# A change to a kernel

A Trainium2 kernel in raw Bass for eight cores. Each change is traced through the code before it is run; then its result is given, and at the end why.

## The inputs

From the reference program:

~~~python
D_MODEL = 2048
BATCH = 4
SEQ = 2048
DEPTH = 2
DEC_BATCH = 128
DEC_SEQ = 1
PAST_LEN = 16384
PAGE_SIZE = 128
HEAD_DIM = 128
POOL_WIDTH = D_MODEL // 4
POOL_WINDOWS = (2, 4, 8, 16)
POOL_GW = POOL_WIDTH // len(POOL_WINDOWS)
POOL_BUF = max(POOL_WINDOWS) - 1
CONV_WIDTH = (D_MODEL - POOL_WIDTH) // 2
CONF_K = 31
SC_WIDTH = D_MODEL - POOL_WIDTH - CONV_WIDTH
SC_K = 3
FFN_K = 3
D_FF = ((8 * D_MODEL // 3 + 255) // 256) * 256
PLE_DIM = 256
IN_COLS = POOL_WIDTH + 2 * CONV_WIDTH + 3 * SC_WIDTH
EPS = 1e-6
kernel_name = "hybrid_pool_conformer_shortconv_decoder_step"
def setup_inputs(seed: int = 0) -> dict:
    key = jax.random.key(seed)
    ks = jax.random.split(key, 32)
    f = jnp.float32
    nrm = lambda k, shape, s: jax.random.normal(k, shape, f) * s
    return {
        "x_prompt": nrm(ks[0], (BATCH, SEQ, D_MODEL), 1.0),
        "x_sample": nrm(ks[1], (DEC_BATCH, DEC_SEQ, D_MODEL), 1.0),
        "p_prompt": nrm(ks[2], (DEPTH, BATCH, SEQ, PLE_DIM), 1.0),
        "p_sample": nrm(ks[3], (DEPTH, DEC_BATCH, DEC_SEQ, PLE_DIM), 1.0),
        "state_pool": nrm(ks[4], (DEPTH, DEC_BATCH, POOL_BUF, POOL_WIDTH), 1.0),
        "state_conf": nrm(ks[5], (DEPTH, DEC_BATCH, CONF_K - 1, CONV_WIDTH), 0.5),
        "state_sc": nrm(ks[6], (DEPTH, DEC_BATCH, SC_K - 1, SC_WIDTH), 0.5),
        "state_ffn": nrm(ks[7], (DEPTH, DEC_BATCH, FFN_K - 1, 2 * D_FF), 1.0),
        "norm_mix": 1.0 + nrm(ks[8], (DEPTH, D_MODEL), 0.02),
        "w_in": nrm(ks[9], (DEPTH, D_MODEL, IN_COLS), D_MODEL ** -0.5),
        "w_pool": nrm(ks[10], (DEPTH, len(POOL_WINDOWS), POOL_GW, POOL_GW), POOL_GW ** -0.5),
        "pool_scale": 1.0 + nrm(ks[11], (DEPTH, POOL_WIDTH), 0.02),
        "conf_dw": nrm(ks[12], (DEPTH, CONF_K, CONV_WIDTH), CONF_K ** -0.5),
        "conf_dw_b": nrm(ks[13], (DEPTH, CONV_WIDTH), 0.02),
        "conf_ln_g": 1.0 + nrm(ks[14], (DEPTH, CONV_WIDTH), 0.02),
        "conf_ln_b": nrm(ks[15], (DEPTH, CONV_WIDTH), 0.02),
        "conf_pw": nrm(ks[16], (DEPTH, CONV_WIDTH, CONV_WIDTH), CONV_WIDTH ** -0.5),
        "conf_pw_b": nrm(ks[17], (DEPTH, CONV_WIDTH), 0.02),
        "sc_conv": nrm(ks[18], (DEPTH, SC_K, SC_WIDTH), SC_K ** -0.5),
        "w_out": nrm(ks[19], (DEPTH, D_MODEL, D_MODEL), D_MODEL ** -0.5),
        "norm_ffn": 1.0 + nrm(ks[20], (DEPTH, D_MODEL), 0.02),
        "w_up": nrm(ks[21], (DEPTH, D_MODEL, 2 * D_FF), D_MODEL ** -0.5),
        "ffn_conv": nrm(ks[22], (DEPTH, FFN_K, 2 * D_FF), FFN_K ** -0.5),
        "w_down": nrm(ks[23], (DEPTH, D_FF, D_MODEL), D_FF ** -0.5),
        "norm_ple": 1.0 + nrm(ks[24], (DEPTH, D_MODEL), 0.02),
        "ple_gate": nrm(ks[25], (DEPTH, D_MODEL, D_MODEL), D_MODEL ** -0.5),
        "ple_proj": nrm(ks[26], (DEPTH, PLE_DIM, D_MODEL), PLE_DIM ** -0.5),
        "norm_final": 1.0 + nrm(ks[27], (D_MODEL,), 0.02),
    }
~~~

## The kernel

This version passes the check below. Parts that the changes do not touch are left out, as marked.

~~~python
import numpy as np
from contextlib import ExitStack
from dataclasses import dataclass
import concourse.bass as bass
import concourse.mybir as mybir
from concourse.bass_utils import run_bass_kernel_spmd
F32 = mybir.dt.float32
BF16 = mybir.dt.bfloat16
AF = mybir.ActivationFunctionType
ALU = mybir.AluOpType
AX = mybir.AxisListType
L = 2
# ... lines 13 to 16 left out
NS = 16
TOK = 1024
HALO = 64
PE_ = HALO + TOK
W = PE_ + NS
# ... lines 22 to 26 left out
CUTS = (0, CUT1, CUT2, W)
WB = 376
# ... lines 29 to 32 left out
JO = (3, 4, 5, 0, 1, 2)
# ... lines 34 to 40 left out
TA_O = TB_O + 2 * WB
GB_O = TA_O + 2 * WB
D4_O = GB_O + W
# ... lines 44 to 47 left out
LNR_O = GB_O + W // 2
# ... lines 49 to 52 left out
HIN_O = ACC_O + 6 * (WB - 12)
# ... lines 54 to 70 left out
    def up(self, *event, by=1):
        self.n += by
        assert event not in self.seen, (self.name, event)
        self.seen[event] = self.n
        return self.handle, by
    def note(self, *event):
        self.seen[event] = self.n
    def at(self, *event):
        return self, self.known[event] if self.known is not None else 1
# ... lines 80 to 82 left out
    def wait_ge(self, signal, value):
        if self.passed.get(signal.name, 0) < value:
            self.e.wait_ge(signal.handle, value)
            self.passed[signal.name] = value
class Banks:
# ... lines 88 to 90 left out
    def take(self, key):
# ... lines 92 to 94 left out
        old, self.held[i] = self.held[i], key
        return i, old
# ... lines 97 to 105 left out
class Squares:
# ... lines 107 to 113 left out
    def sq(self, U, m, b, n):
        o = self.o + self.index[m, b] % self.nsq * (WB // 2)
        return U[:, o:o + WB // 2].bitcast(BF16)[:, 0:n]
# ... lines 117 to 119 left out
    def acc(self, U, b, n):
        o = self.o + self.nsq * WB // 2 + b * WB
        return U[:, o:o + n]
    def half(self, U, i, b, n):
        o = self.o + self.nsq * WB // 2 + 3 * WB + (2 * b + i) * (WB // 2)
        return U[:, o:o + WB // 2].bitcast(BF16)[:, 0:n]
# ... lines 126 to 143 left out
TILES = weight_tiles()
# ... lines 145 to 148 left out
SEMS = ["filled", "a_sq", "a_rstd", "a_gate", "a_row", "a_conv", "a_ln", "a_cat", "a_sc", "a_tap", "a_fin", "a_warm",
        "v_set", "v_row", "v_bank", "v_gate", "v_diag", "v_conv", "v_ln", "v_cat", "v_sc", "v_pool", "v_res", "v_hist", "v_tap", "v_act",
        "v_emb", "v_norm", "g_sum",
        "s_gain", "s_cst", "s_hist", "s_hp0", "s_hp1", "s_hs", "s_hf", "s_fo0", "s_fo1", "s_ns", "s_old", "s_wpl", "s_ptb", "s_ptw", "s_y0", "s_y1"]
SEMS += [f"s_rep{i}" for i in range(4)] + [f"s_hx{i}" for i in range(12)] + [f"s_w{i}" for i in range(NWB)]
def build_program(known):
# ... lines 155 to 157 left out
    xT = dt_in("xT", [128, KC * W])
    pT = dt_in("pT", [L, 128, 2, W])
# ... lines 160 to 172 left out
    yT = dt_out("yT", [128, KC * W])
# ... lines 174 to 179 left out
    with ExitStack() as es:
        sb = lambda n, shp, dt=F32: es.enter_context(nc.sbuf_tensor(n, shp, dt))
        h_t = sb("h", [128, KC * W])
        xa_t = sb("xa", [128, KC, W], BF16)
        xb_t = sb("xb", [128, KC, W], BF16)
        wb_t = sb("wb", [128, NWB, 2048], BF16)
        cst_t = sb("cstt", [128, NCST])
        rstd_t = sb("rstd", [128, W])
        ones_t = sb("ones", [128, 128], BF16)
# ... lines 189 to 191 left out
        U_t = sb("U", [128, NU])
        ps_t = es.enter_context(nc.psum_tensor("ps", [128, 8, 512], F32))
        signals = {n: Signal(n, es.enter_context(nc.semaphore(n)), known.seen[n] if known else None) for n in SEMS}
        (filled, a_sq, a_rstd, a_gate, a_row, a_conv, a_ln, a_cat, a_sc, a_tap, a_fin, a_warm,
         v_set, v_row, v_bank, v_gate, v_diag, v_conv, v_ln, v_cat, v_sc, v_pool, v_res, v_hist, v_tap, v_act,
         v_emb, v_norm, g_sum,
# ... lines 198 to 205 left out
        def span(s, b):
            return ((s, CUT1), (CUT1, CUT2), (CUT2, W))[b]
# ... lines 208 to 211 left out
        def cb(l, b):
            return span(32 * l + 30, b)
        def fb(l, b):
            return span(32 * l + 32, b)
        def cs(name, i0, n=1):
            return cst_t[:, COFF[name] + i0:COFF[name] + i0 + n]
        def Uf(o, n):
            return U_t[:, o:o + n]
        def Ub(o, n):
            return U_t[:, o:o + (n + 1) // 2].bitcast(BF16)[:, 0:n]
        def hv(t, k, n, lo, hi):
            b = 0 if lo < CUT1 else 1 if lo < CUT2 else 2
            c, w = CUTS[b], CUTS[b + 1] - CUTS[b]
            return t[:, KC * c + k * w:KC * c + (k + n) * w].rearrange("p (k w) -> p k w", k=n)[:, :, lo - c:hi - c]
        def h1(k, lo, hi):
            return hv(h_t, k, 1, lo, hi)[:, 0, :]
        def bank_of(key):
            return ps_t[:, banks.of(key), :]
        sq0 = lambda k, n: Ub(k * (WB // 2), n)
        tb = lambda i, n: Uf(TB_O + i * WB, n)
        ta = lambda i, n: Uf(TA_O + i * WB, n)
        Gb = lambda i: Ub(GB_O + i * (W // 2), W)
        sil_v = Ub(0, 6 * W).rearrange("p (j w) -> p j w", j=6)
        d4_v = Ub(D4_O, 1024)
# ... lines 236 to 241 stand in the diff
        psm = lambda i: Uf(i * (W - 30), W - 30)
        u_v = Uf(2 * (W - 30), W)
        pt_v = Uf(LNR_O, 16)
        ph_v = lambda i: Uf(LNR_O + 16 + i * 240, 240)
        acc_v = lambda i, a, n: Uf(ACC_O + (2 * i + a) * (WB - 12), n)
        acc2 = lambda i: Uf(ACC_O + 2 * i * (WB - 12), 2 * (WB - 12)).rearrange("p (a w) -> p a w", a=2)
        hin_v = Uf(HIN_O, 512)
        hcon = lambda i: Uf(HIN_O + 512 + i * 256, 256)
        fst = lambda i: Uf(HIN_O + 1024 + i * 288, 288)
        ptw_v = Ub(0, 2 * D).rearrange("p (k m) -> p k m", k=2)
        ptb_v = Ub(D, 2 * W).rearrange("p (k w) -> p k w", k=2)
        gs = lambda i, n: Uf(GS_O + i * (WB - 12), n)
        pg = lambda i, n: Uf(GS_O + (2 + i) * (WB - 12), n)
        rep = lambda l, i: CT[l][:, 12 * i:12 * i + 4, :]
        def conv_v(l):
            return CT[l][:, 4:16, :].rearrange("p k w -> p (k w)").bitcast(F32).rearrange("p (j w) -> p j w", j=6)
        def catv(l, k, lo, hi):
            if PHYS[k] is None:
                return Ub(SC0_O, W - 30)[:, lo - 32 * l - 30:hi - 32 * l - 30]
            return CT[l][:, PHYS[k], lo:hi]
        def row(l, what, k, b):
            if what == "x" and l or what == "p" and (k + b) % 2 == 0:
                return a_row.at(l, what, k, b)
            return v_row.at(l, what, k, b)
# ... lines 266 to 275 left out
        sums = lambda l, what: {"n": sums_n, "p": sums_p, "e": sums_x if l == 0 else sums_y}[what]
# ... lines 277 to 291 left out
        def conv_at(l, j, b):
            at = {(2, 2): 0, (3, 0): 1, (3, 2): 2} if l == 0 else {(1, 2): 0, (2, 2): 1, (3, 2): 2}
            return at.get((j, b), j - 1 if j > 3 and b == 2 else None)
# ... lines 295 to 298 left out
        def _(e):
            p = Lane(e)
            number = iter(range(len(TILES)))
            def weights(i):
                _, _, nt, _, nk = TILES[i]
                p.wait_ge(*s_w[i % NWB].at(i))
                return wb_t[:, i % NWB, 0:nt * nk * 128].rearrange("p (t k m) -> p t k m", t=nt, k=nk)
            def bank(key):
                i, old = banks.take(key)
                if old is not None:
                    p.wait_ge(*banks.free(old, signals))
                return ps_t[:, i, :]
            def chain(out, ks, lhs, rhs, first=True, key=None):
                for k in ks:
                    ins = e.matmul(out, lhsT=lhs(k), rhs=rhs(k), start=first and k == ks[0], stop=key is not None and k == ks[-1])
                if key is not None:
                    ins.then_inc(*filled.up(*key))
            def product(l, what, key, i, lo, hi, b, o=0, fresh=False):
                out, w = bank(key)[:, o:o + hi - lo], weights(i)
                step = 2 if fresh else KC
                for k in range(0, KC, step):
                    if fresh:
                        p.wait_ge(*row(l, what, k, b))
                        p.wait_ge(*row(l, what, k + 1, b))
                    chain(out, range(k, k + step), lambda c: w[:, 0, c, :], lambda c: XT[l][:, c, lo:hi],
                          k == 0, key if k + step == KC else None)
            def ones(l, what, b, s, o, hi_lo, part=None):
                n = hi_lo
                key = (l, "ss", what, b)
                direct = list(range(KC - s.nd, KC))
                out = (bank(key) if part != 1 else bank_of(key))[:, 0:n]
                if part != 1:
                    if s.split:
                        for i in range(2):
                            p.wait_ge(*g_sum.at(l, what, "half", i, b))
                            e.matmul(out, lhsT=ones_t[:], rhs=s.half(U_t, i, b, n), start=i == 0, stop=False)
                    else:
                        p.wait_ge(*g_sum.at(l, what, "acc", KC - s.nd - 1, b))
                        e.matmul(out, lhsT=onesf_t[:], rhs=s.acc(U_t, b, n), start=True, stop=False)
                todo = direct if part is None else direct[:-2] if part == 0 else direct[-2:]
                for m in todo:
                    p.wait_ge(*a_sq.at(l, what, m, b))
                    ins = e.matmul(out, lhsT=ones_t[:], rhs=s.sq(U_t, m, b, n), start=False, stop=m == KC - 1)
# ... lines 342 to 345 left out
            def first_pairs():
                ws = [next(number) for _ in range(4)]
                names = [("gb", 0), ("ga", 0), ("gb", 1), ("ga", 1)]
                def part(b, out, i, q):
# ... lines 350 to 352 left out
                    chain(out[:, 0:hi - lo], range(4 * q, 4 * q + 4), lambda k: w[:, 0, k, :], lambda k: xa_t[:, k, lo:hi], q == 0,
# ... lines 354 to 356 left out
                def squares(b, out, q):
# ... lines 358 to 360 left out
                    chain(out[:, 0:hi - lo], range(4 * q, 4 * q + 4), lambda k: ones_t[:], lambda k: sq0(k, hi - lo), q == 0, (0, "ss", "x", b) if q == 3 else None)
# ... lines 362 to 391 left out
            def conv(l, j):
                d = d4_v.rearrange("p (r c m) -> p r c m", r=8, c=4)
                rv = rep(l, ALT[j])
                for b in range(3):
                    lo, hi = cb(l, b)
                    hp = min(hi, PE_)
                    key = (l, "conv", j, b)
                    out = bank(key)
                    p.wait_ge(*v_diag.at(l, j))
                    for half in copied(l, j):
                        p.wait_ge(*half.at(l, j))
                    for r in range(8):
                        for c in range(4):
                            ins = e.matmul(out[32 * c:32 * c + 32, 0:hp - lo], lhsT=d[:, r, c, :], rhs=rv[:, c, lo - 4 * r:hp - 4 * r], start=r == 0, stop=r == 7)
                    ins.then_inc(*filled.up(*key))
            def pair(l, j):
                ws = [next(number) for _ in range(2)]
                for b in range(3):
                    lo, hi = zb(l, b)
                    for i, name in enumerate(("gb", "ga")):
                        product(l, "x", (l, name, j, b), ws[i], lo, hi, b, fresh=l == 1 and j == 0 and i == 0)
                        if b == 2:
                            filled.note("w", ws[i])
                        if l and (j, b, i) == (0, 1, 0):
                            ones(0, "e", 2, sums_x, 0, width(*fb(0, 2)))
                    if conv_at(l, j, b) is not None:
                        conv(l, conv_at(l, j, b))
            def triple(l, j, mids=None):
                ws = [next(number) for _ in range(3)]
                for b in range(3):
                    lo, hi = cb(l, b)
                    for i, (name, o) in enumerate((("sh", 2), ("sv", 2), ("sg", 0))):
                        product(l, "x", (l, name, j, b), ws[i], lo - o, hi, b)
                        if b == 2:
                            filled.note("w", ws[i])
                    if mids:
                        mids(b)
            def channels(l, what, b):
# ... lines 430 to 437 stand in the diff
                        channels(l, "var", c)
            def pointwise(l):
                for mp in range(3):
                    i = next(number)
                    for t in range(2):
                        for b in range(3):
                            lo, hi = cb(l, b)
                            key = (l, "pw", 2 * mp + t, b)
                            out, w = bank(key), weights(i)
                            p.wait_ge(*a_ln.at(l, "silu", 2, b))
                            chain(out[:, 0:hi - lo], range(6), lambda k: w[:, t, k, :], lambda k: sil_v[:, k, lo:hi], True, key)
                    filled.note("w", i)
            def pool_in(l, g):
                i = next(number)
                for b in range(3):
                    lo, hi = ub(l, b)
                    product(l, "x", (l, "u", g, b), i, lo, hi, b)
                filled.note("w", i)
            def pool_out(l, g):
                for b in range(3):
                    lo, hi = cb(l, b)
# ... lines 459 to 461 left out
                    p.wait_ge(*v_pool.at(l, "sample", g))
                    chain(out[:, 0:hi - lo], range(1), lambda k: wpl_v[:, g, :], lambda k: CT[l][:, PHYS[g], lo:hi], True, key)
# ... lines 464 to 469 left out
            def mix_out(l):
                order = list(range(4, KC)) + list(range(4))
                def one(i, m, b):
                    lo, hi = cb(l, b)
                    key = (l, "out", m, b)
                    out, w = bank(key)[:, 0:hi - lo], weights(i)
                    for n, k in enumerate(order):
# ... lines 477 to 489 left out
                for b in range(3):
                    for t in range(WTAIL):
                        one(ws[t], KC - WTAIL + t, b)
                        if b and t == 2:
                            ones(l, "n", b - 1, sums_n, 0, width(*cb(l, b - 1)))
            def up(l, q, js):
                ws = {j: [next(number) for _ in range(2)] for j in js}
                for b in range(3):
                    lo, hi = fb(l, b)
                    for j in js:
                        for a in range(2):
                            o = 2 if b and q else 0
                            product(l, "n", (l, "up", j, a, b), ws[j][a], lo if o else lo - 2, hi, b, o, fresh=not q and j == 0 and a == 0)
                            if b == 2:
                                filled.note("w", ws[j][a])
                            if (j, a, b) == (1, 0, 0):
                                ones(l, "n", 2, sums_n, 0, width(*cb(l, 2)))
            def down(l, q):
                for mp in range(KC // 2):
                    i = next(number)
                    for t in range(2):
                        for b in range(3):
# ... lines 512 to 515 left out
                            chain(out[:, 0:hi - lo], range(FGS[q]), lambda k: w[:, t, k, :], lambda k: CT[l][:, (FST[q] + k) % 16, lo:hi], True, key)
                    filled.note("w", i)
            def ffn(l):
                for q in range(len(FGS)):
# ... lines 520 to 523 left out
                    for n, j in enumerate(js):
# ... lines 525 to 529 left out
            def embed(l):
                s = sums(l, "e")
                def step(i, m, b):
# ... lines 533 to 538 left out
                    chain(out[:, 0:hi - lo], range(2), lambda k: ptw_v[:, k, m * 128:(m + 1) * 128], lambda k: ptb_v[:, k, lo:hi], True, key)
# ... lines 540 to 549 left out
                for n, b in enumerate(bs):
# ... lines 551 to 559 left out
            for l in range(L):
# ... lines 561 to 565 left out
                conv(l, 5)
                triple(l, 1, lambda b: channels(l, "mean", b))
# ... lines 568 to 583 left out
        def _(e):
# ... lines 585 to 592 left out
            def root(l, what, b, lo, hi):
                key = (l, "ss", what, b)
                a.wait_ge(*filled.at(*key))
                e.activation(out=rstd_t[:, lo:hi], in_=bank_of(key)[:, 0:hi - lo], func=AF.Ln, scale=1.0 / D, bias=EPS).then_inc(*a_rstd.up(l, what, "log", b))
                banks.freed(key, a_rstd)
                a.wait_ge(*a_rstd.at(l, what, "log", b))
                e.activation(out=rstd_t[:, lo:hi], in_=rstd_t[:, lo:hi], func=AF.Exp, scale=-0.5).then_inc(*a_rstd.up(l, what, b))
# ... lines 600 to 604 left out
            def send(l, j):
                g, rv, z = Gb(j % 2), rep(l, ALT[j]), 32 * l
                a.wait_ge(*v_gate.at(l, j, 2))
                if conv_before(j) is not None:
                    a.wait_ge(*filled.at(l, "conv", conv_before(j), 2))
# ... lines 610 to 613 left out
            def conv(l, j):
                for b in range(3):
                    lo, hi = cb(l, b)
                    hp = min(hi, PE_)
                    key = (l, "conv", j, b)
                    a.wait_ge(*filled.at(*key))
                    a.wait_ge(*s_cst.at())
                    e.activation(out=conv_v(l)[:, j, lo:hp], in_=bank_of(key)[:, 0:hp - lo], func=AF.Identity, bias=cs("cdb", l * 6 + j)).then_inc(*a_conv.up(l, j, b))
                    banks.freed(key, a_conv)
            def pair(l, j):
                for b in range(3):
                    if l and (j, b) == (0, 1):
                        root(0, "e", 2, *fb(0, 2))
                    if conv_at(l, j, b) is not None:
                        conv(l, conv_at(l, j, b))
                    sigmoid(l, j, b)
                send(l, j)
            def triple(l, j, mids=None):
                for b in range(3):
                    lo, hi = cb(l, b)
                    n = hi - lo
                    a.wait_ge(*v_sc.at(l, "v", j, b))
                    if triple_before(j, b):
                        a.wait_ge(*v_cat.at(l, "sc", *triple_before(j, b)))
                    e.activation(out=sct_c(b % 2)[:, 0:n], in_=sct_v(b % 2)[:, 2:2 + n], func=AF.Identity, scale=cs("scw", (l * 6 + j) * 3 + 2)).then_inc(*a_sc.up(l, j, b))
                    if mids:
# ... lines 640 to 645 stand in the diff
            def normed(l, b):
                if b == 0:
                    for c in range(3):
                        lo, hi = cb(l, c)
                        key = (l, "var", c)
                        a.wait_ge(*filled.at(*key))
                        e.activation(out=lnr_v(lo, hi), in_=bank_of(key)[:, 0:hi - lo], func=AF.Ln, scale=1.0 / 768, bias=EPS).then_inc(*a_ln.up(l, "log", c))
                        banks.freed(key, a_ln)
                        a.wait_ge(*a_ln.at(l, "log", c))
                        e.activation(out=lnr_v(lo, hi), in_=lnr_v(lo, hi), func=AF.Exp, scale=-0.5).then_inc(*a_ln.up(l, "rstd", c))
                lo, hi = cb(l, b)
                for j in JO:
                    a.wait_ge(*v_ln.at(l, "out", j, b))
                    e.activation(out=sil_v[:, j, lo:hi], in_=conv_v(l)[:, j, lo:hi], func=AF.Silu, scale=cs("lng", l * 6 + j), bias=cs("lnb", l * 6 + j)).then_inc(*a_ln.up(l, "silu", j, b))
            def pointwise(l):
                a.wait_ge(*a_ln.at(l, "silu", JO[-1], 2))
                for m in range(6):
                    for b in range(3):
                        lo, hi = cb(l, b)
                        key = (l, "pw", m, b)
                        a.wait_ge(*filled.at(*key))
                        e.activation(out=catv(l, 4 + m, lo, hi), in_=bank_of(key)[:, 0:hi - lo], func=AF.Identity, bias=cs("pwb", l * 6 + m)).then_inc(*a_cat.up(l, "pw", m, b))
                        banks.freed(key, a_cat)
            def pool_out(l, g):
                for b in range(3):
                    lo, hi = cb(l, b)
# ... lines 672 to 675 left out
            def square(l, what, m, b, lo, hi):
                s, n = sums(l, what), hi - lo
                if m == 0:
                    e.activation(out=s.acc(U_t, b, n), in_=h1(m, lo, hi), func=AF.Square).then_inc(*a_sq.up(l, what, m, b))
                    return
                if s.before(m, b):
                    om, ob = s.before(m, b)
                    if om < KC - s.nd:
                        a.wait_ge(*g_sum.at(l, what, "acc", om, ob))
                    else:
                        a.wait_ge(*filled.at(l, "ss", what, ob))
                e.activation(out=s.sq(U_t, m, b, n), in_=h1(m, lo, hi), func=AF.Square).then_inc(*a_sq.up(l, what, m, b))
            def mix_out(l):
                for m, b in OUT_ORDER:
                    if b and m == KC - WTAIL + 2:
                        root(l, "n", b - 1, *cb(l, b - 1))
                    a.wait_ge(*v_res.at(l, "out", m, b))
                    square(l, "n", m, b, *cb(l, b))
# ... lines 694 to 708 left out
            def silu(l, j, b, i3):
                lo, hi = fb(l, b)
                a.wait_ge(*(v_tap.at(l, j, "sample") if b == 2 else v_tap.at(l, j, 0, b)))
                e.activation(out=acc_v(i3, 0, hi - lo), in_=acc_v(i3, 0, hi - lo), func=AF.Silu).then_inc(*a_gate.up(l, "ffn", j, b))
            def ffn(l):
                behind = None
                for q in range(len(FGS)):
                    for js, b in up_steps(q):
                        for j in js:
                            if (q, j, b) == (0, 1, 0):
                                root(l, "n", 2, *cb(l, 2))
# ... lines 720 to 727 left out
            def embed(l):
# ... lines 729 to 739 left out
                for n, (m, b) in enumerate(order):
# ... lines 741 to 749 left out
                    if last and n == len(order) - 1:
                        a.wait_ge(*v_set.at("ones"))
                        e.activation(out=scr_t[:], in_=ones_t[:, 0:1], func=AF.Ln).then_inc(*a_warm.up())
# ... lines 753 to 755 left out
                if last:
                    root(l, "e", LAST[2], *fb(l, LAST[2]))
                    for i, (k, nk) in enumerate(END_ROWS):
# ... lines 759 to 762 left out
            for l in range(L):
# ... lines 764 to 782 left out
                conv(l, 5)
# ... lines 784 to 796 left out
        def _(e):
# ... lines 798 to 817 left out
                    banks.freed(key, v_bank)
            def mix(l, j, b):
                lo, hi = zb(l, b)
                n, i = hi - lo, (b + j) % 2
                v.wait_ge(*a_gate.at(l, j, b))
                v.wait_ge(*v_bank.at(l, "ga", j, b))
                if j > 1:
                    for half in copied(l, j - 2):
                        v.wait_ge(*half.at(l, j - 2))
                e.tensor_tensor(out=Gb(j % 2)[:, lo:hi], in0=ta(i, n), in1=tb(i, n), op=ALU.mult).then_inc(*v_gate.up(l, j, b))
                gated[i] = (l, j, b)
                if b == 2:
                    if l:
                        v.wait_ge(*s_ns.at(0))
                    o = PE_ - 30 - lo
                    e.tensor_tensor(out=ns_t[:, OFF_C + 46 * j:OFF_C + 46 * j + 46], in0=ta(i, n)[:, o:o + 46], in1=tb(i, n)[:, o:o + 46], op=ALU.mult).then_inc(*v_gate.up(l, j, "state"))
                    gated[i] = (l, j, "state")
            def diagonals(l, j):
                wide = cs("cd4", (l * 6 + j) * 32, 32).unsqueeze(2).broadcast_to([128, 32, 32])
                unit = cs("id4", 0, 32).unsqueeze(1).broadcast_to([128, 32, 32])
                v.wait_ge(*s_cst.at())
# ... lines 839 to 851 stand in the diff
                v.wait_ge(*s_hist.at(l, j))
                e.tensor_tensor(out=p3, in0=p3, in1=cs("cdh", o, 30).unsqueeze(1).broadcast_to([128, 16, 30]), op=ALU.mult).then_inc(*v_conv.up(l, "taps", j))
                v.wait_ge(*v_conv.at(l, "taps", j))
                e.tensor_reduce(out=r1_v, in_=p3, axis=AX.X, op=ALU.add).then_inc(*v_conv.up(l, "sum", j))
                v.wait_ge(*v_conv.at(l, "sum", j))
                v.wait_ge(*v_gate.at(l, j, "state"))
                e.scalar_tensor_tensor(out=r1_v, in0=ns_t[:, OFF_C + 46 * j + 30:OFF_C + 46 * j + 46], scalar=cs("cdh", o + 30), in1=r1_v,
                                       op0=ALU.mult, op1=ALU.add).then_inc(*v_conv.up(l, "now", j))
                v.wait_ge(*v_conv.at(l, "now", j))
                e.tensor_scalar(out=conv_v(l)[:, j, PE_:W], in0=r1_v, scalar1=cs("cdb", l * 6 + j), scalar2=None, op0=ALU.add).then_inc(*v_conv.up(l, "sample", j))
                v.wait_ge(*v_conv.at(l, "sample", j))
# ... lines 863 to 869 stand in the diff
                        diagonals(l, diag_at(l, j, b))
            def short_state(l):
                s4 = shs_v.rearrange("p (j k b) -> p j k b", j=6, k=2)
                v.wait_ge(*s_hs.at(l))
                e.tensor_tensor(out=s4, in0=s4, in1=cs("scw", l * 18, 18).rearrange("p (j k) -> p j k", j=6)[:, :, 0:2].unsqueeze(3).broadcast_to([128, 6, 2, 16]),
                                op=ALU.mult).then_inc(*v_hist.up(l, "short", 0))
                v.wait_ge(*v_hist.at(l, "short", 0))
                e.tensor_tensor(out=s4[:, :, 0, :], in0=s4[:, :, 0, :], in1=s4[:, :, 1, :], op=ALU.add).then_inc(*v_hist.up(l, "short", 1))
            def triple(l, j, mids=None):
                o = (l * 6 + j) * 3
                s4 = shs_v.rearrange("p (j k b) -> p j k b", j=6, k=2)
                for b in range(3):
                    lo, hi = cb(l, b)
                    n = hi - lo
                    npr = min(hi, PE_) - lo
                    V, cv = sct_v(b % 2), sct_c(b % 2)
                    key = (l, "sh", j, b)
                    v.wait_ge(*filled.at(*key))
                    v.wait_ge(*rstd_x(l, b))
                    v.wait_ge(*(v_cat.at(l, "sc", *((j, b - 1) if b else (j - 1, 2))) if b or j else v_gate.at(l, 5, "state")))
                    e.tensor_tensor(out=sct_h[:, 0:n + 2], in0=bank_of(key)[:, 0:n + 2], in1=rstd_t[:, lo - 2:hi], op=ALU.mult).then_inc(*v_bank.up(*key))
# ... lines 891 to 903 left out
                    for k in (1, 0):
                        if k == 0:
                            v.wait_ge(*v_sc.at(l, "tap", j, b, 1))
                        e.scalar_tensor_tensor(out=cv[:, 0:npr], in0=V[:, k:k + npr], scalar=cs("scw", o + k), in1=cv[:, 0:npr], op0=ALU.mult, op1=ALU.add).then_inc(*v_sc.up(l, "tap", j, b, k))
                    if b == 2:
                        e.tensor_copy(out=ns_t[:, OFF_S + 18 * j:OFF_S + 18 * j + 18], in_=V[:, npr:npr + 18]).then_inc(*v_sc.up(l, "state", j))
                        v.wait_ge(*v_hist.at(l, "short", 1))
                        e.tensor_tensor(out=cv[:, npr:n], in0=cv[:, npr:n], in1=s4[:, j, 0, :], op=ALU.add).then_inc(*v_sc.up(l, "sample", j))
                        v.wait_ge(*v_sc.at(l, "sample", j))
# ... lines 913 to 916 left out
            def centred(l, b):
                lo, hi = cb(l, b)
                key = (l, "mean", b)
                v.wait_ge(*filled.at(*key))
                for j in JO:
                    e.scalar_tensor_tensor(out=conv_v(l)[:, j, lo:hi], in0=bank_of(key)[:, 0:hi - lo], scalar=-1.0 / 768, in1=conv_v(l)[:, j, lo:hi],
                                           op0=ALU.mult, op1=ALU.add).then_inc(*v_ln.up(l, "mean", j, b))
                banks.freed(key, v_ln)
            def normed(l, b):
                lo, hi = cb(l, b)
                v.wait_ge(*a_ln.at(l, "rstd", 2))
                for j in JO:
                    v.wait_ge(*a_ln.at(l, "sq", j, b))
                    e.tensor_tensor(out=conv_v(l)[:, j, lo:hi], in0=conv_v(l)[:, j, lo:hi], in1=lnr_v(lo, hi), op=ALU.mult).then_inc(*v_ln.up(l, "out", j, b))
            def pointwise(l):
                for m in range(6):
                    lo = cb(l, 0)[0]
                    v.wait_ge(*a_cat.at(l, "pw", m, 0))
                    e.tensor_tensor(out=catv(l, 4 + m, lo, HALO), in0=catv(l, 4 + m, lo, HALO), in1=cs("mask", lo, HALO - lo), op=ALU.mult).then_inc(*v_cat.up(l, "mask", m))
            def pool_in(l, g):
                for b in range(3):
# ... lines 938 to 940 left out
                    if g < 3:
                        v.wait_ge(*v_pool.at(l, "sample", g + 1))
                    e.tensor_tensor(out=u_v[:, lo:hi], in0=bank_of(key)[:, 0:hi - lo], in1=rstd_t[:, lo:hi], op=ALU.mult).then_inc(*v_bank.up(*key))
                    banks.freed(key, v_bank)
            def pool_sums(l, g):
                w, z, c0 = POOLW[g], 32 * l, 32 * l + 30
                v.wait_ge(*v_bank.at(l, "u", g, 2))
                e.tensor_copy(out=ns_t[:, OFF_P + 31 * g:OFF_P + 31 * g + 31], in_=u_v[:, PE_ - 15:W]).then_inc(*v_pool.up(l, "state", g))
                src, so = u_v, 0
                for i in range(g + 1):
# ... lines 951 to 954 left out
                    e.tensor_tensor(out=dst[:, lo - 14:PE_ - 14], in0=src[:, lo - so:PE_ - so], in1=src[:, lo - sh - so:PE_ - sh - so], op=ALU.add).then_inc(*v_pool.up(l, "sum", g, i))
                    src, so = dst, 14
                d, hist = CT[l][:, PHYS[g], c0:W], ph_v(g % 2)
                v.wait_ge(*v_pool.at(l, "sum", g, g))
                e.scalar_tensor_tensor(out=d[:, 0:PE_ - c0], in0=src[:, c0 - so:PE_ - so], scalar=1.0 / w, in1=u_v[:, c0:PE_], op0=ALU.mult, op1=ALU.subtract).then_inc(*v_pool.up(l, "mean", g))
                e.tensor_tensor(out=pt_v, in0=src[:, HALO - so:HALO - so + 16], in1=cs("invc", 16 * g, 16), op=ALU.mult).then_inc(*v_pool.up(l, "few", g))
                v.wait_ge(*v_pool.at(l, "few", g))
                e.tensor_tensor(out=d[:, HALO - c0:HALO - c0 + 16], in0=pt_v, in1=u_v[:, HALO:HALO + 16], op=ALU.subtract).then_inc(*v_pool.up(l, "first", g))
                v.wait_ge(*s_hp[g % 2].at(l, g))
                v.wait_ge(*v_pool.at(l, "first", g))
                e.tensor_reduce(out=pt_v, in_=hist.rearrange("p (s b) -> p s b", b=16)[:, 16 - w:15, :].rearrange("p s b -> p b s"), axis=AX.X, op=ALU.add).then_inc(*v_pool.up(l, "hist", g))
                v.wait_ge(*v_pool.at(l, "hist", g))
                e.tensor_tensor(out=pt_v, in0=pt_v, in1=u_v[:, PE_:W], op=ALU.add).then_inc(*v_pool.up(l, "window", g))
                v.wait_ge(*v_pool.at(l, "window", g))
                e.scalar_tensor_tensor(out=d[:, PE_ - c0:W - c0], in0=pt_v, scalar=1.0 / w, in1=u_v[:, PE_:W], op0=ALU.mult, op1=ALU.subtract).then_inc(*v_pool.up(l, "sample", g))
            def add(l, key, m, b, lo, hi):
                v.wait_ge(*filled.at(*key))
                e.tensor_tensor(out=h1(m, lo, hi), in0=bank_of(key)[:, 0:hi - lo], in1=h1(m, lo, hi), op=ALU.add).then_inc(*v_res.up(*key))
                banks.freed(key, v_res)
            def norm_rows(l, b, ks):
                lo, hi = cb(l, b)
# ... lines 976 to 979 left out
            def mix_out(l):
                for m, b in OUT_ORDER:
                    add(l, (l, "out", m, b), m, b, *cb(l, b))
# ... lines 983 to 985 left out
            def ffn_hist(l, q):
# ... lines 987 to 992 left out
                if q > 1:
                    v.wait_ge(*v_tap.at(l, FST[q - 1] - 1, "sample"))
                e.tensor_tensor(out=hcon(q % 2)[:, 0:32 * nj].rearrange("p (q b) -> p q b", b=16), in0=h5[:, :, 0, :], in1=h5[:, :, 1, :], op=ALU.add).then_inc(*v_hist.up(l, "ffn", q))
            def taps(l, q, j, b, behind):
# ... lines 997 to 1000 left out
                for i in range(2):
# ... lines 1002 to 1012 left out
                    for k in (1, 0):
                        if k == 0:
                            v.wait_ge(*v_tap.at(l, j, i, b, 1))
                        ins = e.scalar_tensor_tensor(out=acc_v(i3, i, npr), in0=out[:, k:k + npr], scalar=cs("ffw", o + 3 * i + k), in1=acc_v(i3, i, npr), op0=ALU.mult, op1=ALU.add)
# ... lines 1017 to 1026 left out
                if b == 2:
# ... lines 1028 to 1030 left out
                    e.tensor_tensor(out=av[:, :, npr:n], in0=av[:, :, npr:n], in1=hcon(q % 2)[:, ho:ho + 32].rearrange("p (a b) -> p a b", a=2), op=ALU.add).then_inc(*v_tap.up(l, j, "sample"))
                return j, b, i3
            def act(l, j, b, i3):
                lo, hi = fb(l, b)
                v.wait_ge(*a_gate.at(l, "ffn", j, b))
                v.wait_ge(*(v_tap.at(l, j, "sample") if b == 2 else v_tap.at(l, j, 1, b)))
                e.tensor_tensor(out=CT[l][:, j % 16, lo:hi], in0=acc_v(i3, 0, hi - lo), in1=acc_v(i3, 1, hi - lo), op=ALU.mult).then_inc(*v_act.up(l, j, b))
            def down(l, q):
                for m, b in DOWN_ORDER:
                    lo, hi = fb(l, b)
                    add(l, (l, "down", q, m, b), m, b, lo, hi)
# ... lines 1042 to 1044 left out
            def ffn(l):
                behind, left = None, list(range(0, KC, 4))
                for q in range(len(FGS)):
                    ffn_hist(l, q)
                    for n, (js, b) in enumerate(up_steps(q)):
# ... lines 1050 to 1066 left out
            def embed(l):
                order = ple_order(l)
                def rest(n):
# ... lines 1070 to 1079 left out
                    e.tensor_tensor(out=h1(m, lo, hi), in0=pg(n % 2, w), in1=h1(m, lo, hi), op=ALU.add).then_inc(*v_emb.up(l, "h", m, b))
                for n, (m, b) in enumerate(order):
# ... lines 1082 to 1099 left out
            e.memset(ones_t[:], 1.0).then_inc(*v_set.up("ones in bfloat16"))
            e.memset(onesf_t[:], 1.0).then_inc(*v_set.up("ones"))
            for l in range(L):
# ... lines 1103 to 1107 left out
                    gate(0, 0, 0)
                    mix(0, 0, 0)
                    first_rows(1, 0)
                    gate(0, 1, 0)
                    first_rows(1, 1)
                    mix(0, 1, 0)
                    first_rows(1, 2)
                    first_rows(1, 3)
                    first_rows(2, 0)
                    gate(0, 0, 1)
                    first_rows(2, 1)
                    mix(0, 0, 1)
                    gate(0, 1, 1)
                    first_rows(2, 2)
                    mix(0, 1, 1)
                    first_rows(2, 3)
                    gate(0, 0, 2)
                    gate(0, 1, 2)
                    mix(0, 0, 2)
                    mix(0, 1, 2)
                for j in range(0 if l else 2, 6):
# ... lines 1129 to 1135 stand in the diff
                pointwise(l)
                pool_in(l, 3)
                pool_sums(l, 3)
                triple(l, 4)
                pool_in(l, 2)
                pool_sums(l, 2)
                pool_in(l, 1)
                pool_sums(l, 1)
                pool_in(l, 0)
                pool_sums(l, 0)
                triple(l, 5)
                mix_out(l)
                ffn(l)
                embed(l)
        @block.gpsimd
        def _(e):
            g = Lane(e)
            number = iter(range(len(TILES)))
            def load():
# ... lines 1155 to 1160 stand in the diff
                if i >= NWB:
# ... lines 1162 to 1167 stand in the diff
            def pool_weights(l):
                if l:
                    g.wait_ge(*filled.at(0, "ss", "p", 2))
                e.dma_start(out=wpl_v, in_=w_pool[l * 512:(l + 1) * 512, :].rearrange("(g c) d -> c g d", c=128)).then_inc(*s_wpl.up(l, by=16))
            def embedding(l):
                z = 32 * l
                g.wait_ge(*filled.at(l, "ss", "n", 2))
                e.dma_start(out=ptw_v, in_=ple_proj[l * 256:(l + 1) * 256, :].rearrange("(k p) m -> p k m", p=128)).then_inc(*s_ptw.up(l, by=16))
                e.dma_start(out=ptb_v[:, :, z:W], in_=pT[l, :, :, z:W]).then_inc(*s_ptb.up(l, by=16))
            def sum_of(l, what, m, b, n):
                s = sums(l, what)
                if m == 0 or m >= KC - s.nd:
                    return
                acc, sq = s.acc(U_t, b, n), s.sq(U_t, m, b, n)
                g.wait_ge(*a_sq.at(l, what, m, b))
                if m > 1:
                    g.wait_ge(*g_sum.at(l, what, "acc", m - 1, b))
                split = s.split and m == KC - s.nd - 1
                if split:
                    if what == "p":
                        for i in range(2):
                            g.wait_ge(*s_fo[i].at(l, 4 + i))
                    e.tensor_tensor(out=s.half(U_t, 0, b, n), in0=acc, in1=sq, op=ALU.add).then_inc(*g_sum.up(l, what, "half", 0, b))
                    g.wait_ge(*g_sum.at(l, what, "half", 0, b))
                e.tensor_tensor(out=acc, in0=acc, in1=sq, op=ALU.add).then_inc(*g_sum.up(l, what, "acc", m, b))
                if split:
                    g.wait_ge(*g_sum.at(l, what, "acc", m, b))
                    e.tensor_tensor(out=s.half(U_t, 1, b, n), in0=acc, in1=s.half(U_t, 0, b, n), op=ALU.subtract).then_inc(*g_sum.up(l, what, "half", 1, b))
            def mix_out(l):
                for m, b in OUT_ORDER:
                    lo, hi = cb(l, b)
# ... lines 1199 to 1215 left out
            def embed(l):
                order = ple_order(l)
                for n, (m, b) in enumerate(order):
# ... lines 1219 to 1235 left out
        def _(e):
            s = Lane(e)
            def send(l, j, halves):
                g, rv, z = Gb(j % 2), rep(l, ALT[j]), 32 * l
                s.wait_ge(*v_gate.at(l, j, 2))
                if conv_before(j) is not None:
                    s.wait_ge(*filled.at(l, "conv", conv_before(j), 2))
# ... lines 1243 to 1246 left out
            def conv_state(l, j):
                if j:
                    s.wait_ge(*v_conv.at(l, "sum", j - 1))
                elif l:
# ... lines 1251 to 1254 left out
            def pool_state(l, g):
                if g < 2:
                    s.wait_ge(*v_pool.at(l, "hist", g + 2))
                else:
                    s.wait_ge(*v_ln.at(l, "out", JO[-1], 2))
# ... lines 1260 to 1274 left out
            for b in range(3):
                w = CUTS[b + 1] - CUTS[b]
                for q in range(4):
                    o, n = KC * CUTS[b] + 4 * q * w, 4 * w
# ... lines 1279 to 1282 left out
            for l in range(L):
# ... lines 1284 to 1288 left out
                for j in range(1 if l else 2, 6):
                    for b in range(3):
                        c = conv_at(l, j, b)
# ... lines 1292 to 1310 left out
            for i, (k, nk) in enumerate(END_ROWS):
# ... lines 1312 to 1334 left out
def prepare_inputs(inp):
# ... lines 1336 to 1379 left out
    def cols(prompt, half, sample):
        t0 = half * TOK - HALO
        lead = prompt[t0:t0 + HALO] if half else np.zeros_like(prompt[0:HALO])
        return _fm(np.concatenate([lead, prompt[t0 + HALO:t0 + HALO + TOK], sample], 0))
    in_maps = []
    for c in range(NCORE):
        b, half = c // 2, c % 2
        sl = slice(NS * c, NS * (c + 1))
        m = dict(shared)
        xc = cols(x_prompt[b], half, x_sample[sl, 0])
        m["xT"] = np.concatenate([xc[:, :, CUTS[i]:CUTS[i + 1]].reshape(128, -1) for i in range(3)], 1)
        m["pT"] = np.stack([cols(p_prompt[l, b], half, p_sample[l, sl, 0]) for l in range(L)], 0)
# ... lines 1392 to 1397 left out
        for g, w in enumerate(POOLW):
            for i in range(16):
                invc[g, i] = 1.0 / min(w, half * TOK + i + 1)
        cc[:, COFF["invc"]:COFF["invc"] + 64] = invc.reshape(1, 64)
        cc[:, COFF["mask"]:COFF["mask"] + HALO] = float(half)
# ... lines 1403 to 1405 left out
def assemble(results):
# ... lines 1407 to 1416 left out
    for c in range(NCORE):
        r = results[c]
        b, half = c // 2, c % 2
        sl = slice(NS * c, NS * (c + 1))
        yc = np.asarray(r["yT"])
        Y = _unfm(np.concatenate([yc[:, KC * CUTS[i]:KC * CUTS[i + 1]].reshape(128, KC, -1) for i in range(3)], 2)[:, :, HALO:])
        y_prompt[b, half * TOK:(half + 1) * TOK] = Y[0:TOK]
# ... lines 1424 to 1430 left out
        for l in range(L):
# ... lines 1432 to 1434 left out
            if half == 1:
# ... lines 1436 to 1456 left out
~~~

## The check

Each version is built for the chip and then run in the instruction-level simulator with its race detector on. The run must end, and the outputs must be finite and agree with the reference within bounds. A version can fail by a data race, a semaphore race, a deadlock, NaN or inf, wrong values, a read of memory that it has not written, or a refusal by the build. The simulator fills memory that was never written with NaN and refuses most reads of bytes that still belong to an earlier tile. The race detector takes semaphore waits and drains, with what follows from them, as order. Queue order serves between TensorE's matmuls and transposes, except in the row-tile case below; on another engine it does not order a compute instruction's write after an earlier compute instruction's read, whatever the distance. It also counts as data races, when nothing orders them, two engines on one PSUM bank and 32-partition quadrant, reads included; two matmuls from different row tiles of one tiling mode into one bank and quadrant; and two Pool instructions in which different Q7 cores both read or both write the same 16 partitions, the cores being counted from each operand's start partition. A wait on an engine's compute instruction covers its earlier compute instructions. Most reads of SBUF or PSUM bytes last written under another tensor's name are refused, padding included.

## Change 1, to the kernel above

~~~diff
--- before.py
+++ after.py
@@ -236,6 +236,10 @@
         hst_v, r1_v, shs_v = Uf(HST_O, 480), Uf(R1_O, 16), Uf(SHS_O, 192)
         wpl_v = Ub(WPL_O, 512).rearrange("p (g d) -> p g d", g=4)
         lnr_v = lambda lo, hi: Uf(LNR_O + lo, hi - lo)
+        mean_acc = lambda lo, hi: Uf(3 * (W // 2) + lo, hi - lo)
+        mean_half = lambda i, lo, hi: sil_v[:, 1 + i, lo:hi]
+        var_acc = lambda b, n: Uf(LNR_O + CUTS[b], n)
+        var_half = lambda i, b, n: Ub((LNR_O + W, LNR_O + CUTS[2])[b] + i * (WB // 2), n)
         sct_h = Uf(TB_O, WB + 2)
         sct_v = lambda i: Uf(TB_O + (1 + i) * (WB + 2), WB + 2)
         sct_c = lambda i: Uf(TB_O + 3 * (WB + 2) + i * WB, WB)
@@ -430,8 +434,16 @@
                 lo, hi = cb(l, b)
                 key = (l, what, b)
                 out = bank(key)
-                p.wait_ge(*(v_conv.at(l, "cast", 5, b) if what == "mean" else a_ln.at(l, "sq", 2, b)))
-                chain(out[:, 0:hi - lo], range(6), lambda k: ones_t[:], lambda k: sil_v[:, k, lo:hi], True, key)
+                n = hi - lo
+                if what == "mean":
+                    p.wait_ge(*g_sum.at(l, "mean half", 1, b))
+                    chain(out[:, 0:n], range(2), lambda k: ones_t[:], lambda k: mean_half(k, lo, hi), True, key)
+                elif b < 2:
+                    p.wait_ge(*g_sum.at(l, "var half", 1, b))
+                    chain(out[:, 0:n], range(2), lambda k: ones_t[:], lambda k: var_half(k, b, n), True, key)
+                else:
+                    p.wait_ge(*a_ln.at(l, "sq", 2, b))
+                    chain(out[:, 0:n], range(6), lambda k: ones_t[:], lambda k: sil_v[:, k, lo:hi], True, key)
             def variances(l, b):
                 if b == 0:
                     for c in range(3):
@@ -640,6 +652,7 @@
                         mids(b)
             def centred(l, b):
                 lo, hi = cb(l, b)
+                a.wait_ge(*g_sum.at(l, "mean half", 1, 2))
                 for j in JO:
                     a.wait_ge(*v_ln.at(l, "mean", j, b))
                     e.activation(out=sil_v[:, j, lo:hi], in_=conv_v(l)[:, j, lo:hi], func=AF.Square).then_inc(*a_ln.up(l, "sq", j, b))
@@ -839,13 +852,6 @@
                 if j:
                     v.wait_ge(*filled.at(l, "conv", j - 1, 2))
                 e.tensor_tensor(out=d4_v.rearrange("p (q m) -> p q m", q=32), in0=unit, in1=wide, op=ALU.mult).then_inc(*v_diag.up(l, j))
-            def conv(l, j):
-                for b in range(3):
-                    lo, hi = cb(l, b)
-                    if b == 2:
-                        sample(l, j)
-                    v.wait_ge(*a_conv.at(l, j, b))
-                    e.tensor_copy(out=sil_v[:, j, lo:hi], in_=conv_v(l)[:, j, lo:hi]).then_inc(*v_conv.up(l, "cast", j, b))
             def sample(l, j):
                 o = (l * 6 + j) * 31
                 p3 = hst_v.rearrange("p (s b) -> p b s", b=16)
@@ -863,7 +869,7 @@
             def pair(l, j):
                 for b in range(3):
                     if conv_at(l, j, b) is not None:
-                        conv(l, conv_at(l, j, b))
+                        sample(l, conv_at(l, j, b))
                     gate(l, j, b)
                     mix(l, j, b)
                     if diag_at(l, j, b) is not None:
@@ -1129,7 +1135,7 @@
                     pair(l, j)
                 short_state(l)
                 triple(l, 0, lambda b: diagonals(l, 5) if b == 0 else None)
-                conv(l, 5)
+                sample(l, 5)
                 triple(l, 1, lambda b: centred(l, b))
                 triple(l, 2, lambda b: normed(l, b))
                 triple(l, 3)
@@ -1155,6 +1161,12 @@
                 i = next(number, None)
                 if i is None:
                     return
+                l, n = divmod(i, len(TILES) // L)
+                if n in (12, 14, 16, 18, 21):
+                    mean_sums(l, {12: 1, 14: 2, 16: 3, 18: 4, 21: 5}[n])
+                if n == 21:
+                    for b in range(2):
+                        var_sums(l, b)
                 name, t, nt, k0, nk = TILES[i]
                 if i in (1, 4):
                     g.wait_ge(*s_hx[2 if i == 1 else 9].at())
@@ -1162,6 +1174,41 @@
                     g.wait_ge(*filled.at("w", i - NWB))
                 src = mats[name][t:t + nt, :, k0 * 128:(k0 + nk) * 128].rearrange("t p c -> p t c")
                 e.dma_start(out=wb_t[:, i % NWB, 0:nt * nk * 128].rearrange("p (t c) -> p t c", t=nt), in_=src).then_inc(*s_w[i % NWB].up(i, by=16))
+            def mean_sums(l, j):
+                for b in range(3):
+                    lo, hi = cb(l, b)
+                    acc, new = mean_acc(lo, hi), conv_v(l)[:, j, lo:hi]
+                    if j == 1:
+                        g.wait_ge(*a_conv.at(l, 0, b))
+                    else:
+                        g.wait_ge(*g_sum.at(l, "mean", j - 1, b))
+                    g.wait_ge(*a_conv.at(l, j, b))
+                    if b == 2:
+                        g.wait_ge(*v_conv.at(l, "sample", j))
+                    if j == 5:
+                        e.tensor_tensor(out=mean_half(0, lo, hi), in0=acc, in1=new, op=ALU.add).then_inc(*g_sum.up(l, "mean half", 0, b))
+                        g.wait_ge(*g_sum.at(l, "mean half", 0, b))
+                    e.tensor_tensor(out=acc, in0=acc if j > 1 else conv_v(l)[:, 0, lo:hi], in1=new, op=ALU.add).then_inc(*g_sum.up(l, "mean", j, b))
+                    if j == 5:
+                        g.wait_ge(*g_sum.at(l, "mean", j, b))
+                        e.tensor_tensor(out=mean_half(1, lo, hi), in0=acc, in1=mean_half(0, lo, hi), op=ALU.subtract).then_inc(*g_sum.up(l, "mean half", 1, b))
+            def var_sums(l, b):
+                lo, hi = cb(l, b)
+                n = hi - lo
+                acc = var_acc(b, n)
+                for i, j in enumerate(JO):
+                    g.wait_ge(*a_ln.at(l, "sq", j, b))
+                    if i == 0:
+                        continue
+                    if i > 1:
+                        g.wait_ge(*g_sum.at(l, "var", i - 1, b))
+                    new, old = sil_v[:, j, lo:hi], acc if i > 1 else sil_v[:, JO[0], lo:hi]
+                    if i == 5:
+                        e.tensor_tensor(out=var_half(0, b, n), in0=acc, in1=new, op=ALU.add).then_inc(*g_sum.up(l, "var half", 0, b))
+                        g.wait_ge(*g_sum.at(l, "var half", 0, b))
+                    e.tensor_tensor(out=acc, in0=old, in1=new, op=ALU.add).then_inc(*g_sum.up(l, "var", i, b))
+                g.wait_ge(*g_sum.at(l, "var", 5, b))
+                e.tensor_tensor(out=var_half(1, b, n), in0=acc, in1=var_half(0, b, n), op=ALU.subtract).then_inc(*g_sum.up(l, "var half", 1, b))
             def loads(n):
                 for _ in range(n):
                     load()
~~~

### Trace

1. Hunks in order.
 - Views: `mean_acc` (float columns 3·(W//2)+lo of U), `mean_half` (bf16 rows 1 and 2 of `sil_v`), `var_acc` (LNR_O+CUTS[b]), `var_half` (LNR_O+W for b=0, LNR_O+CUTS[2] for b=1, step WB//2).
 - PE `channels`: mean becomes two matmuls over halves; var becomes two for b<2 and stays six for b=2; the waits before the halves move to `g_sum`.
 - ACT `centred`: one added wait on "mean half" 1, 2.
 - DVE: `conv` with its bf16 cast is removed; `pair` and the tail call `sample` directly.
 - Pool `load`: runs `mean_sums` before tiles 12, 14, 16, 18, 21 of a layer and `var_sums` for b=0, 1 before tile 21.
 - Pool: the two new functions, all on `g_sum`.

2. Sizes. W = 64+1024+16 = 1104, WB = 376, WB//2 = 188. CUT1 and CUT2 are defined on lines left out, but printed strides bound them. `acc_v` has stride WB-12 = 364 and `acc2` cuts rows of exactly 364, used up to n = hi-lo of `fb`. Block 2 has W-CUT2 columns, so CUT2 >= 740. Block 1 has CUT2-CUT1 <= 364, so CUT1 >= 376. `ta`, `tb` and `sq0` slots of WB bound block 0, loaded with CUTS[1]-CUTS[0] columns, to about 376. Hence CUTS = (0, 376, 740, 1104), widths 376, 364, 364.

3. Mean buffers. `sil_v` row j occupies floats 552j to 552j+552. `mean_acc` is 1656 to 2760, which is rows 3 and 4; the halves are rows 1 and 2, floats 552 to 1656. These are disjoint. Do the ACT squares overwrite a live accumulator? `a.wait_ge(*g_sum.at(l, "mean half", 1, 2))` follows the last Pool instruction of the mean work, and a wait on an engine's compute instruction covers its earlier compute instructions. Do they overwrite halves PE still reads? A square of block b waits on `v_ln` "mean" j, b, whose writer waited on `filled.at(l, "mean", b)`, and rows 1 and 2 are used at columns of that block only. Closed.

4. Removed cast and its waits. DVE `conv` waited on `a_conv(l, j, b)`. `mean_sums` now has `g.wait_ge(*a_conv.at(l, j, b))` and, for b=2, `v_conv` "sample" j, which covers the sample columns DVE writes. For j=1 it also waits on `a_conv(l, 0, b)`; sample 0 precedes sample 1 on DVE. DVE `centred` rewrites `conv_v` after `filled` mean b, which follows "mean half" 1, b, hence Pool's reads of that block. These conditions are met.

5. First write of the mean region in layer 1. The bytes held `ptw_v` and `ptb_v`. The first accumulator write waits on conv 1 through `a_conv`, which waited on `filled`; PE had read the embedding operands earlier, and MATMULs complete in program order per the Trainium skill's TensorE page. Ordered.

6. Could Pool hang? Layer tiles run 0-11 pairs, 12-14 triple 0, 15-17 triple 1, 18-20 triple 2, 21 onward triple 3. The sums before tile 12 need conv 1, at pair 3 b=0 in layer 0 (tiles 6, 7): already issued. Those before tile 18 need conv 4 at pair 5 (tiles 10, 11). Those before 21 need conv 5, after triple 0. PE then stops in triple 1 block 0 for "mean half" with tiles 15-17 not yet noted; loads 18 to 20 therefore need 20-NWB <= 14, so NWB >= 6. NWB is on a line left out, so this stays undecided. `var_sums` for b=0, 1 needs squares made in triple 1, whose weights are issued already; PE asks for tile 21 only later. No other cycle shows.

7. `var_acc` against old contents. LNR_O = GB_O+552 covers Gb(1) and the diagonals at GB_O+1104. Pool's first write follows `a_ln` "sq", then `v_ln`, then filled mean, which PE raises after conv 5; conv 5 waited on the copies that read Gb(1). Closed for those.

8. Does any `var_half` meet another? Offsets from LNR_O, layer 0:
 - b=0, n=346, 173 floats each: half 0 is 1104 to 1277, half 1 is 1292 to 1465.
 - b=1, n=364, 182 floats each: half 0 is 740 to 922, half 1 starts at 740+188 = 928 and ends at 1110.
So half 1 of block 1 covers floats 1104 to 1109, which are the first 12 bf16 elements of half 0 of block 0. In layer 1, b=0 still starts at 1104 and b=1 keeps n=364, so the overlap repeats.

9. Is that overlap ordered? Pool runs `var_sums(l, 0)`, then `var_sums(l, 1)`. The latter waits only on `a_ln.at(l, "sq", j, 1)` and its own `g_sum` values, before `e.tensor_tensor(out=var_half(1, b, n), ...)`. The PE reader of block 0 waits on `g_sum.at(l, "var half", 1, 0)` and reads `var_half(k, 0, n)` for k=0, 1. It runs in triple 2, from `channels(l, "var", c)` with c=0. Does Pool wait on `filled` (l, "var", 0)? No line in `var_sums` does, and the ACT squares of block 1 come from triple 1, so they carry no such order. Does PE wait on (1, 1) before reading block 0? Only for c=1, after that read. Tile 21, issued after the Pool work, is first used in triple 3. Neither direction is ordered.

10. Could the CUT inference escape this? Overlap needs CUT2+188+(CUT2-CUT1)/2 > 1104. With CUT2 = 740 it holds while CUT1 < 388, and CUT1 beyond 376 would overrun the WB slots. A larger CUT2 only adds overlap. If the Pool write comes first, PE sums block 1's residuals into 12 columns of block 0's variance, so values may be slightly off too.

11. Remaining places. The Ln writes of `lnr_v` follow `filled` var c: block 0 covers 30 to 376, over a finished accumulator; block 2 covers 740 to 1104 after PE has read var 1. Pool operands are all SBUF with two inputs, legal there.

12. Ranking: the unordered Pool write of block 1's second half against the PE read of block 0's first half exists in both layers on every schedule. The NWB question is only possible, and wrong values would follow from the same overlap. The forecast is a data race in U between Pool and TensorE, in layer 0 around triple 2.

Verdict before the run: it fails with a data race (chance of passing: 5 in 100).

### Result

The version failed with a data race.

~~~text
RaceCondition: Single-core race (core 0)
READ(U) without proper synchronization with prior op WRITE(U) which is Pool instruction #61, but this READ is only synchronized with Pool instructions through #54.
Prior Instruction I-34812 :  PL TensorTensor out=[dt.bfloat16@U_set+12592:[[16544, 128], [1, 364]]] in=[dt.float32@U_set+5744:[[8272, 128], [1, 364]], dt.bfloat16@U_set+12216:[[16544, 128], [1, 364]]] op=AluOpType.subtract  update:S[g_sum]++1
Current Instruction I-1729 :  PE Matmult out=[dt.float32@ps_set+512:[[4096, 128], [1, 346]]] in=[dt.bfloat16@U_set+12944:[[16544, 128], [1, 346]], dt.bfloat16@ones_set:[[128, 128], [1, 128]]] start_tensor_calc=True stop_tensor_calc=False tile_size=(128, 128) tile_position=(0, 0) 
~~~

## Trying a fix

Steps 8 and 9 found it: the message's Pool #61 writes `var_half(1, 1, n)` at bf16 12592 to 12955, while the PE matmul reads `var_half(0, 0, n)` from 12944. The new view's stride `WB // 2` is at fault; 182 floats ends block 1 exactly where block 0 begins.

~~~diff
--- before.py
+++ after.py
@@ -240,5 +240,5 @@
         mean_half = lambda i, lo, hi: sil_v[:, 1 + i, lo:hi]
         var_acc = lambda b, n: Uf(LNR_O + CUTS[b], n)
-        var_half = lambda i, b, n: Ub((LNR_O + W, LNR_O + CUTS[2])[b] + i * (WB // 2), n)
+        var_half = lambda i, b, n: Ub((LNR_O + W, LNR_O + CUTS[2])[b] + i * ((WB - 12) // 2), n)
         sct_h = Uf(TB_O, WB + 2)
         sct_v = lambda i: Uf(TB_O + (1 + i) * (WB + 2), WB + 2)
~~~

Block 1's halves become floats 740 to 922 and 922 to 1104 from LNR_O; block 0's become 1104 to 1277 and 1286 to 1459. Each holds 182 floats or fewer, so the reported overlap is gone in both layers, with no added wait and no larger footprint. What remains is a hidden fault later on: reuse of the history bytes in layer 1, whose wait is left out, or a Pool stall there. Both seem unlikely. Chance of passing: 80 in 100.

The patched version passed the check.

The pass confirms that a step of 182 floats removes the reported overlap and that neither the hidden fault nor the Pool stall feared in the forecast shows up in the check; the patched version was not run on a chip. The patch cures the fault: it adds no wait and gives up nothing of the change. The forecast's spans for block 0 are layer 0's; in layer 1, where n = 314, each half holds 157 floats. The printed code shows no other place to mend.

## Why change 1 failed

The check's rule decides the case: of two accesses by different engines to the same bytes, at least one of them a write, the later must be ordered after the earlier by semaphore waits or drains. Before the change, PE summed the six rows of `sil_v` at the block's own columns, and blocks have disjoint columns, so no block's write touched bytes that another block's read used. The new `var_half` views are packed by offset and step instead, and lose that protection; `mean_half` still uses the block's own columns.

A chip can be harmed by the failing version: the Trainium skill's architecture page calls unsynced concurrent access to the same memory a real hazard. If the write lands first, PE reads block 1's residuals in place of block 0's half 0 in 12 columns, so nearly all of the variance there is lost (not run).

The trace in hindsight. The forecast of the trace was right. Steps 8 and 9 decided it: the 12 shared elements and the missing wait on `filled` (l, "var", 0). The message also bears out the inferred sizes: the read puts LNR_O at 6472 - 1104 = 5368, so CUT1 = 5744 - 5368 = 376 and CUT2 = 6108 - 5368 = 740, with n = 346 and 364. Step 10 is false in one point: values would not be only "slightly off". Half 0 holds the rounded sum itself and half 1 only its rounding residual, so a write that lands first replaces the main part of the variance in those 12 columns with residuals, which can even be negative. Step 6 left NWB open; the patched version, which keeps the same Pool load order, passed, so no deadlock follows from it. Step 9's placing of the block 0 read in triple 2 rests on a left-out call of `variances`; the message shows the race without it.

To carry over. When scratch views for several blocks are packed by offset and step, compute the end of each block's last view from its real width against the next view's start; where they overlap, look for waits or drains that order the write after the other block's last reader, directly or through other engines, or before that block's own first write.
